# A change to a kernel

A Trainium2 kernel in Tile. Each change is traced through the code before it is run; then its result is given, and at the end why.

## The inputs

From the reference program:

~~~python
D_MODEL = 1024
BATCH = 1
SEQ = 512
DEPTH = 4
CHUNK = 64
QBLOCK = 128
ROPE_THETA = 10000.0
EPS = 1e-6
N_MIXERS = 3
N_A = (DEPTH + 2) // 3
N_B = (DEPTH + 1) // 3
N_C = DEPTH // 3
A_WIDTH = D_MODEL
CONV_WIDTH = 3
B_HEADS = 16
B_HEAD_DIM = 64
B_WIDTH = B_HEADS * B_HEAD_DIM
IDX_HEADS = 8
IDX_DIM = 64
IDX_ROPE_DIM = 32
TOPK_MAX = 256
B_IN_COLS = 4 * B_WIDTH + IDX_HEADS * IDX_DIM + IDX_DIM + IDX_HEADS
C_HEADS = 16
C_Q_LORA = 384
C_KV_LORA = 256
C_NOPE = 64
C_ROPE = 32
C_V = 64
C_QK = C_NOPE + C_ROPE
C_WIDTH = C_HEADS * C_V
C_IN_COLS = C_Q_LORA + C_KV_LORA + C_ROPE + C_WIDTH
DEPTH_2 = 1
CTX_LEN = 256
GRID_W = 64
NA_HEADS = 8
HEAD_DIM = 64
NA_WIDTH = NA_HEADS * HEAD_DIM
NA_WIN_ROWS = 8
NA_WIN_COLS = 16
GM_GROUPS = 8
GM_CHUNK = 128
GM_WIDTH = D_MODEL // 2
GM_GROUP_DIM = GM_WIDTH // GM_GROUPS
PEER_HEADS = 8
PEER_N_KEYS = 128
PEER_EXPERTS = PEER_N_KEYS * PEER_N_KEYS
PEER_TOPK = 16
PEER_QDIM = 256
PEER_HALF = PEER_QDIM // 2
PEER_BLOCK = 128
def setup_inputs(seed=0):
    out = dict(first_inputs(seed))
    for name, value in second_inputs(seed + 1).items():
        if name != "x":
            out[name + "_2"] = value
    return out
def setup_inputs(seed=0):
    import zlib
    import numpy as np
    out = dict(_drawn_inputs(seed))
    spreads = {}
    factors = {'a_conv_b': 2.838,
     'b_norm': 4.298,
     'b_q_norm': 8.0,
     'b_k_norm': 8.0,
     'c_norm': 8.0,
     'c_q_lat_norm': 8.0,
     'c_kv_lat_norm': 8.0,
     'c_q_norm': 8.0,
     'c_k_norm': 8.0,
     'ctx_2': 8.0,
     'c_ctx_2': 5.755,
     'ada_b_2': 4.896,
     'norm1_g_2': 28.963,
     'norm2_g_2': 200.0,
     'na_rpb_2': 200.0,
     'gm_ln_g_2': 200.0,
     'gm_bs_2': 64.0,
     'w_proj_a_2': 3.868,
     'final_g_2': 180.287,
     'peer_u_2': 2.773}
    for name, (base, spread) in spreads.items():
        noise = np.random.default_rng([zlib.crc32(name.encode()), seed]).standard_normal(out[name].shape)
        drawn = base * np.exp(spread * noise) if base else spread * noise
        out[name] = __import__('jax').numpy.asarray(drawn.astype(out[name].dtype))
    for name, factor in factors.items():
        out[name] = (out[name] * factor).astype(out[name].dtype)
    return out
~~~

## The kernel

This version passes the check below. Parts that the changes do not touch are left out, as marked.

~~~python
import itertools
import numpy as np
from contextlib import ExitStack, contextmanager
import concourse.bacc as bacc
import concourse.bass as bass
import concourse.tile as tile
from concourse import bass_utils, mybir
from concourse._compat import with_exitstack
F32 = mybir.dt.float32
F32R = mybir.dt.float32r
I32 = mybir.dt.int32
U32 = mybir.dt.uint32
AF = mybir.ActivationFunctionType
OP = mybir.AluOpType
# ... lines 15 to 17 left out
KD = 8
S = 512
NT = 4
# ... lines 21 to 29 left out
TD = 3
ND = 320
HALF = 64
# ... lines 33 to 35 left out
class Stream:
# ... lines 37 to 40 left out
        self.units, self.pos, self.loaded, self.split = units, 0, 0, 0
        self.al, self.asp = ahead_load, ahead_split
        self.r, self.hl = {}, {}
# ... lines 44 to 48 left out
            t = pool.tile([128, ap.shape[1]], F32, name="wraw")
# ... lines 50 to 54 left out
    def _split(self, upto):
        nc = self.nc
        while self.split < min(self.loaded, upto):
# ... lines 58 to 60 left out
            h = self.hi.tile([128, n], F32R, name="whi")
# ... lines 62 to 65 left out
            else:
                nc.vector.tensor_tensor(l, t, h.bitcast(F32), OP.subtract)
            self.hl[self.split] = (h, l)
            self.split += 1
    def next(self, key):
        assert self.units[self.pos][0] == key, (self.units[self.pos][0], key)
        self.pos += 1
        self.pump()
        return self.hl.pop(self.pos - 1)
@with_exitstack
def program(ctx, tc, A, out, upto=99, dbg=None):
    nc = tc.nc
    V, SC, G, PE = nc.vector, nc.scalar, nc.gpsimd, nc.tensor
    dbg = dbg or {}
    const = ctx.enter_context(tc.tile_pool(name="const", bufs=1))
    bigp = ctx.enter_context(tc.tile_pool(name="big", bufs=5))
    wraw = ctx.enter_context(tc.tile_pool(name="wraw", bufs=2))
    whi = ctx.enter_context(tc.tile_pool(name="whi", bufs=4))
    wlo = ctx.enter_context(tc.tile_pool(name="wlo", bufs=4))
    sm = ctx.enter_context(tc.tile_pool(name="sm", bufs=2))
    w2 = ctx.enter_context(tc.tile_pool(name="w2", bufs=8))
    psp = {}
    @contextmanager
    def layer_pools(l):
        g = 2 if l in (1, 2) else 3
        with tc.tile_pool(name=f"g{l}", bufs=g, space=PSUM) as psp["g"], tc.tile_pool(name=f"a{l}", bufs=8 - g, space=PSUM) as psp["a"]:
            with tc.tile_pool(name=f"layer{l}", bufs=1) as lp:
                yield lp
    dram = ctx.enter_context(tc.tile_pool(name="dram", bufs=1, space=bass.MemoryType.DRAM))
    def big(shape, dt, name):
        return bigp.tile(shape, dt, name=name, tag="big")
    def bank(shape=(128, S), pool="a"):
        return psp[pool].tile(list(shape), F32, name="bank" + pool, tag="bank" + pool)
    def gbank():
        return bank(pool="g")
    def tmp(shape, dt=F32, name="w2"):
        return w2.tile(shape, dt, name=name, tag="w2")
    ldp = ctx.enter_context(tc.tile_pool(name="ld", bufs=2))
    def loaded(src, shape=(128, S), pool=None):
        t = pool.tile(list(shape), F32, name="z") if pool else ldp.tile(list(shape), F32, name="ld", tag="ld")
        nc.sync.dma_start(t, src)
        return t
    units = []
    def plan(name, order=None):
        a = A[name]
        n = a.shape[0]
        for i in (order if order is not None else range(n)):
            units.append(((name, i), a[i]))
    plan("a_in0")
# ... lines 115 to 132 stand in the diff
    for m in range(NT):
        plan("w_k", [m])
        plan("w_v", [m])
    plan("w_g")
    for m in range(NT):
        for name in ("w_k", "w_v", "w_q"):
            plan(name, [m])
        plan("w_gates", [m - 1] if m else [])
    plan("w_gates", list(range(3, 16)))
    plan("w_p")
    plan("w_out")
    for m in range(0, 16, 2):
        plan("p_wq", [m, m + 1])
        if m >= 16 - 2 * EARLY:
            plan("p_u", [m // 2 - 8 + EARLY])
    plan("p_u", list(range(EARLY, AHEAD + MORE)))
    for i in range(128):
        plan("p_v", [i])
        if MORE <= i < 128 - AHEAD:
            plan("p_u", [i + AHEAD])
    W = Stream(nc, (wraw, whi, wlo), units, 4, 2)
    gains = const.tile([128, 53], F32, name="gains")
    nc.sync.dma_start(gains, A["gains"])
    x0 = big([128, KD, S], F32, "X")
    for n in range(4):
        nc.sync.dma_start(x0[:, 2 * n:2 * n + 2], A["xT"][:, 2 * n:2 * n + 2])
        if n < 2:
            W.al = n + 1
            W.pump()
    ident = const.tile([128, 128], F32, name="ident")
    nc.sync.dma_start(ident, A["ident"])
# ... lines 164 to 167 left out
    W.al = 4
    accp = ctx.enter_context(tc.tile_pool(name="acc", bufs=1))
    def rsqrt(v, n, name):
        y = sm.tile([128, n], F32, name="rs_y" + name)
        t = sm.tile([128, n], F32, name="rs_t" + name)
        V.tensor_scalar(y.bitcast(I32), v.bitcast(I32), -0.5, 1597463007.0, OP.mult, OP.add)
        for _ in range(3):
# ... lines 175 to 178 left out
    class Normed:
# ... lines 180 to 200 left out
        def form(self, k, ts=slice(None)):
# ... lines 202 to 207 left out
        def finish(self, row=True):
            nt = self.n // 128
            ps = bank()
            for t in range(nt):
                PE.matmul(ps[:, t:t + 1], self.acc[:, t * 128:(t + 1) * 128], ones, start=True, stop=True)
            v = sm.tile([128, nt], F32, name="nv")
            V.tensor_scalar(v, ps[:, :nt], 1.0 / D, EPS, OP.mult, OP.add)
            self.r = rsqrt(v, nt, "n")
            if row:
                pr = bank()
                for t in range(nt):
                    PE.transpose(pr[:, t * 128:(t + 1) * 128], self.r[:, t:t + 1].to_broadcast([128, 128]), ident)
                self.row = self.sums[1] if self.sums else accp.tile([128, self.n], F32, name="row", tag="acc")
                SC.activation(self.row, pr[:, :self.n], AF.Copy)
    def gemm_t(ps, w, xh, xl, kk, o=0, ks=None):
        h, l = w
        for k in ks or range(kk):
            a, b = (x[:, o + k * 128:o + (k + 1) * 128] for x in (h, l))
            PE.matmul(ps, a, xh[:, k, :], start=k == 0, stop=False)
            PE.matmul(ps, a, xl[:, k, :], start=False, stop=False)
            PE.matmul(ps, b, xh[:, k, :], start=False, stop=k == kk - 1)
    def gemm_pair(keys, nrm, mix):
        ws, ps = [W.next(k) for k in keys], [gbank() for _ in keys]
# ... lines 231 to 234 left out
    def split(src, h, l, scale=None):
        SC.activation(h, src, AF.Copy)
        V.tensor_tensor(l, src, h.bitcast(F32), OP.subtract)
    def short_conv(j, nrm, after, lp, src, dst, side):
# ... lines 239 to 241 left out
        OH = big([128, KD, S], F32R, "OH")
        OL = big([128, KD, S], F32R, "OL")
        nrm.finish(row=True)
# ... lines 245 to 278 left out
    def out_proj(name, oh, ol, after, src, dst, gate=None):
        for m in range(KD):
            w = W.next((name, m))
            xo = loaded(src[:, m, :])
            ps = gbank()
            gemm_t(ps, w, oh, ol, KD)
            x = xo if dst[1] else dst[0][:, m, :]
            if gate is None:
                V.tensor_tensor(x, ps, xo, OP.add)
            else:
                V.scalar_tensor_tensor(x, ps, gate[:, m:m + 1], xo, OP.mult, OP.add)
            if after is not None:
                after.add(m, x)
            if dst[1]:
                nc.sync.dma_start(dst[0][:, m, :], x)
# ... lines 294 to 296 left out
    def row(name):
# ... lines 298 to 323 left out
    def rope_tables(lp, half, lo, g=None, scale=1.0, name="", tiles=None):
        c, s = tiles or (lp.tile([128, NT, 2 * half], F32, name=name + x) for x in "cs")
        for a in range(2):
            d, o = slice(a * half, (a + 1) * half), slice((1 - a) * half, (2 - a) * half)
            sg = -1.0 if a == 0 else 1.0
            if g is None:
                V.tensor_scalar(c[:, :, d], trig[:, 0, :, lo:lo + half], scale, None, OP.mult)
                V.tensor_scalar(s[:, :, d], trig[:, 1, :, lo:lo + half], sg * scale, None, OP.mult)
            else:
                V.scalar_tensor_tensor(c[:, :, d], trig[:, 0, :, lo:lo + half], scale,
                                       g[:, None, d].to_broadcast([128, NT, half]), OP.mult, OP.mult)
                V.scalar_tensor_tensor(s[:, :, d], trig[:, 1, :, lo:lo + half], sg * scale,
# ... lines 336 to 355 left out
    def gemm_n(keys, c, kqs, xh, xl, evac, nt=NT):
        us = [W.next(k) for k in keys]
        blocks = [(h[:, q * c:(q + 1) * c], l[:, q * c:(q + 1) * c]) for (h, l), n in zip(us, kqs) for q in range(n)]
        for t in range(nt):
            ps = gbank()[:, :c]
            for k, (wh, wl) in enumerate(blocks):
# ... lines 362 to 364 left out
                PE.matmul(ps, b, wh, start=False, stop=k == len(blocks) - 1)
            evac(t, ps)
    def gemm_m(key, n, xh, xl, scale, out):
        h, l = W.next(key)
        ps = gbank()
        for k in range(KD):
            a, b = (x[:, k * n:(k + 1) * n] for x in (h, l))
            PE.matmul(ps[:n], a, xh[:, k, :], start=k == 0, stop=False)
            PE.matmul(ps[:n], a, xl[:, k, :], start=False, stop=False)
            PE.matmul(ps[:n], b, xh[:, k, :], start=False, stop=k == KD - 1)
        x = tmp([128, S])
        SC.activation(x[:n], ps[:n], AF.Copy)
        p = bank()
        for t in range(NT):
# ... lines 379 to 389 stand in the diff
        PE.matmul(o, q[0][qs], k[0][ks], start=True, stop=False)
        PE.matmul(o, q[0][qs], k[1][ks], start=False, stop=False)
        PE.matmul(o, q[1][qs], k[0][ks], start=False, stop=True)
    def dots_pair(os, q, k, qs, ks):
        for i, (x, y) in enumerate(((0, 0), (0, 1), (1, 0))):
            for a, o in enumerate(os):
                p = slice(64 * a, 64 * a + 64)
                PE.matmul(o, q[x][p, qs], k[y][p, ks], start=i == 0, stop=i == 2)
    class Fixed:
        def __init__(self, pool, **tiles):
            self.pool, self.tiles = pool, {n: itertools.cycle(t) for n, t in tiles.items()}
        def tile(self, shape, dt, name, bufs):
            if name not in self.tiles:
                return self.pool.tile(shape, dt, name=name, bufs=bufs)
            return next(self.tiles[name])
    chunk_mask = const.tile([128, S], F32, name="chunk_mask")
    V.memset(chunk_mask, 0.0)
    V.memset(chunk_mask[0:64, S - 64:], BIG)
    def softmax(lg, mask, p, rs):
        mn = sm.tile([128, 1], F32, name="mn", bufs=8)
# ... lines 410 to 483 stand in the diff
        V.tensor_copy(w, rs.rearrange("p a t -> p t a")[:, :, :, None].to_broadcast([128, NT, 2, 64]))
        p = bank()
# ... lines 486 to 502 stand in the diff
        QS = big([128, 4096], F32, "QS")
        QI = QS[:, :2048].rearrange("p (t d) -> p t d", t=NT)
        ci, si = rope_tables(lp, 16, 32, tiles=[QS[:, o:o + 128].rearrange("p (t d) -> p t d", t=NT) for o in (3744, 3872)])
        KI = QS[:, 2048:2048 + 544].rearrange("p (t d) -> p t d", t=NT)
        nrm.finish()
        def ev_qi(c):
            def evac(t, ps):
                x = QI[:, t, c * 256:(c + 1) * 256]
                SC.activation(x, ps, AF.Copy, scale=nrm.r[:, t:t + 1])
# ... lines 512 to 514 left out
        def ev_ki(t, ps):
            SC.activation(KI[:, t, 64:], ps, AF.Copy, scale=nrm.r[:, t:t + 1])
# ... lines 517 to 523 left out
        ki = pair_t(lambda t: KI[:, t, :128])
        masks = {0: chunk_mask[:, S - 128:]}
        score = {1: QS[:, 2592:2848], 2: QS[:, 2848:3232], 3: QS[:, 3232:3744]}
        for m in range(4):
            qi = pair_t(lambda t: QI[:, t, m * 128:(m + 1) * 128])
            for t in range(1, NT):
                n = 128 * (t + 1)
                for a in range(2):
                    h, pp = 2 * m + a, slice(64 * a, 64 * a + 64)
                    ps = bank()
                    dots(ps[:, :n], qi, ki, (pp, slice(t * 128, t * 128 + 128)), (pp, slice(0, n)))
                    rl = tmp([128, n])
                    SC.activation(rl, ps[:, :n], AF.Relu)
                    if h == 0:
                        V.tensor_scalar(score[t], rl, wi[:, t, h:h + 1], None, OP.mult)
                    else:
                        V.scalar_tensor_tensor(score[t], rl, wi[:, t, h:h + 1], score[t], OP.mult, OP.add)
        def topk(t):
            n = 128 * (t + 1)
            x = score[t]
            V.memset(x[0:64, n - 64:n], -3.0e38)
            for _ in range(16):
                m8 = sm.tile([128, 8], F32, name="m8")
# ... lines 547 to 549 left out
            masks[t] = x
        def project(s_):
            qk = []
            for j, (name, c, s) in enumerate((("q2", cq, sq_), ("k2", ck, sk))):
                ss = sm.tile([128, NT, 4], F32, name=f"ss{j}")
                x4 = lp.tile([128, NT, 256], F32, name=name, bufs=2)
                def evac(t, ps):
                    q2 = tmp([128, 4, 64])
                    SC.activation(x4[:, t], ps, AF.Copy, scale=nrm.r[:, t:t + 1])
                    SC.activation(q2.rearrange("p h d -> p (h d)"), ps, AF.Square, scale=nrm.r[:, t:t + 1])
                    V.tensor_reduce(ss[:, t], q2, AX.X, OP.add)
# ... lines 561 to 570 stand in the diff
            for i in range(2):
                for j, (x4, ss, c, s) in enumerate(qk):
                    h2 = slice(2 * i, 2 * i + 2)
                    x = x4.rearrange("p t (h d) -> p t h d", d=64)[:, :, h2]
                    rms = sm.tile([128, NT, 2], F32, name="rms")
                    V.tensor_scalar(rms, ss[:, :, h2], 1.0 / 64, EPS, OP.mult, OP.add)
                    r = rsqrt(rms.rearrange("p t h -> p (t h)"), 8, "h").rearrange("p (t h) -> p t h", h=2)
                    if j == 0:
                        f = r.rearrange("p t h -> p h t")
                        V.tensor_copy(rq[:, 0, h2], f)
                        V.tensor_scalar(rq[:, 1, h2], f, -1.0, None, OP.mult)
                    else:
                        V.tensor_tensor(x, x, r[:, :, :, None].to_broadcast([128, NT, 2, 64]), OP.mult)
# ... lines 584 to 608 stand in the diff
        topk(2)
# ... lines 610 to 616 stand in the diff
        CH, CL = C1[:, :5], C2[:, :5]
        cq, sq_ = rope_tables(lp, 16, 32, row("c_q")[:, 64:], -float(np.float32(96 ** -0.5)), "mq")
        ck, sk = rope_tables(lp, 16, 32, row("c_k")[:, 64:], 1.0, "mk")
        qg, gg = (lp.tile([96, 1], F32, name=n) for n in ("qg", "gg"))
        V.memset(gg, 1.0)
        for t, n in ((qg, "c_q"), (gg, "c_k")):
            nc.sync.dma_start(t[:64], A["rows"][0, ROWS[n][0]:ROWS[n][0] + 64, None])
        V.scalar_tensor_tensor(gg[:64], qg[:64], -float(np.float32(96 ** -0.5)), gg[:64], OP.mult, OP.mult)
        fac = lp.tile([128, 2, NT], F32, name="fac")
        nrm.finish()
        lat_ps = bank()
        for i, (m0, m1) in enumerate(((0, 3), (3, 5))):
            acc = tmp([128, S])
            for m in range(m0, m1):
                w = W.next(("c_lat", m))
                ps = gbank()
                gemm_t(ps, w, nrm.h, nrm.l, KD)
                g = gains[:, 32 + m:33 + m]
                SC.activation(CH[:, m], ps, AF.Copy, scale=g)
                V.scalar_tensor_tensor(CL[:, m], ps, g, CH[:, m].bitcast(F32), OP.mult, OP.subtract)
# ... lines 637 to 644 left out
        v8 = sm.tile([128, 2, NT], F32, name="v8")
        r2 = sm.tile([128, NT], F32, name="r2x")
        V.tensor_tensor(r2, nrm.r, nrm.r, OP.mult)
        for i, n in enumerate((384, 256)):
# ... lines 649 to 652 left out
        KR = lp.tile([128, NT, 32], F32, name="KR")
        kr2 = lp.tile([128, NT], F32, name="kr2")
        def ev_kr(t, ps):
            SC.activation(KR[:, t], ps, AF.Copy, scale=nrm.r[:, t:t + 1])
            q2 = sm.tile([128, 32], F32, name="krq")
            SC.activation(q2, KR[:, t], AF.Square, accum_out=kr2[:, t:t + 1])
            rope(KR[:, t, None, :], ck[:, t], sk[:, t], 16, 1)
        gemm_m(("c_kr", 0), 32, nrm.h, nrm.l, nrm.r, ev_kr)
        def project(g):
# ... lines 662 to 668 stand in the diff
                SC.activation(Q[:, t].rearrange("p h d -> p (h d)"), ps, AF.Copy, scale=fac[:, 0, t:t + 1])
                SC.activation(q2.rearrange("p h d -> p (h d)"), ps, AF.Square, scale=fac[:, 0, t:t + 1])
                V.tensor_reduce(ss[:, 0, t], q2, AX.X, OP.add)
            gemm_n([("c_uqa", g), ("c_uqb", g)], 384, (2, 1), CH[:, 0:3], CL[:, 0:3], ev_q)
            yield
            def ev_kv(t, ps):
                f = fac[:, 1, t:t + 1]
                ps = ps.rearrange("p (h d) -> p h d", d=128)
                q2 = tmp([128, 4, 64])
                SC.activation(q2, ps[:, :, :64], AF.Square, scale=f)
# ... lines 679 to 687 stand in the diff
            yield
            s_ = ss.rearrange("p a t h -> p (a t h)")
            V.tensor_scalar(s_, s_, 1.0 / 96, EPS, OP.mult, OP.add)
            r = rsqrt(s_, 32, "h").rearrange("p (a t h) -> p a t h", a=2, t=NT)
            V.tensor_copy(rq[:, 0], r[:, 0].rearrange("p t h -> p h t"))
            V.tensor_scalar(rq[:, 1], rq[:, 0], -1.0, None, OP.mult)
            for i in range(2):
                h2 = slice(2 * i, 2 * i + 2)
                def rb(a, n):
                    return r[:, a, :, h2, None].to_broadcast([128, NT, 2, n])
                rope4(Q[:, :, h2, 64:], cq, sq_, 16, 2)
                kn = K[:, :, h2, :64]
# ... lines 700 to 738 stand in the diff
        cbs = big([128, 2, D], F32, "cbs")
        for i, c in enumerate(("c", "c_ctx")[:n]):
            nc.sync.dma_start(cbs[:, i], A[c].to_broadcast([128, D]))
            SC.activation(cbs[:, i], cbs[:, i], AF.Silu)
        return cbs
    def ada_part(lp, n):
        w = lp.tile([128, D], F32, name="adaw", bufs=2)
        nc.sync.dma_start(w, A["ada_w"][n])
        c, k = divmod(n, KD)
        if c < 2:
            half = sm.tile([128, 2], F32, name="half")
# ... lines 750 to 766 left out
    def ctx_norm():
        raw = big([128, KD + 2, 256], F32, "ctx")
        nc.sync.dma_start(raw[:, :KD], A["ctxT"])
        HC = big([128, 2, KD, 256], F32R, "HC")
# ... lines 771 to 774 left out
        n.finish()
# ... lines 776 to 778 left out
    def second(nrm, after, lp, src, dst):
        def ctx_keys(w):
            pc = gbank()
            gemm_t(pc[:, :256], w, hc[0].h, hc[0].l, KD)
            CK = lp.tile([128, 2, 256], F32R, name="nck", bufs=NT)
            split(pc[:, :256], CK[:, 0], CK[:, 1])
            return CK
        def ctx_values(w):
# ... lines 787 to 793 left out
            CV = lp.tile([128, 256], F32, name="ncv", bufs=NT)
# ... lines 795 to 854 left out
        def project(m):
            KK, QQ = (lp.tile([128, 2, S], F32R, name=n, bufs=2) for n in ("kk", "qq"))
            VV = lp.tile([128, S], F32, name="vv", bufs=2)
            CK, CV = ctx[m]
            done[m] = [*((x[:, 0], x[:, 1]) for x in (QQ, KK)), VV, (CK[:, 0], CK[:, 1]), CV]
            w = W.next(("w_k", m))
            ps = gbank()
            gemm_t(ps, w, nrm.h, nrm.l, KD)
            x = cols_first(ps)
            for lo, n, to in ((56, 8, 0), (0, 56, 64)):
                h, l = (KK[:, i, to:to + 8 * n].rearrange("p (c r) -> p c r", r=8) for i in range(2))
                split(x[:, lo:lo + n], h, l)
            yield
            w = W.next(("w_v", m))
            ps = gbank()
            gemm_t(ps, w, nrm.h, nrm.l, KD)
            x = cols_first(ps)
            vt = tmp([128, S])
            for lo, n, to in ((56, 8, 0), (0, 56, 64)):
                SC.activation(vt[:, to:to + 8 * n].rearrange("p (c r) -> p c r", r=8), x[:, lo:lo + n], AF.Copy)
            p = bank()
            for b in range(NT):
                PE.transpose(p[:, b * 128:(b + 1) * 128], vt[:, b * 128:(b + 1) * 128], ident)
            SC.activation(VV, p, AF.Copy)
            yield
            w = W.next(("w_q", m))
            ps = gbank()
            gemm_t(ps, w, nrm.h, nrm.l, KD)
            x = cols_first(ps)
            h, l = (QQ[:, i].rearrange("p (c r) -> p c r", r=8) for i in range(2))
            SC.activation(h, x, AF.Copy, scale=0.125)
            V.scalar_tensor_tensor(l, x, 0.125, h.bitcast(F32), OP.mult, OP.subtract)
            yield
        bias = [lp.tile([128, S], F32, name=f"bias{i}") for i in range(2)]
# ... lines 889 to 891 left out
        done, P, rs, y = {}, {}, {}, {}
        def first(m, cb):
            QQ, KK, _, CK, _ = done[m]
            if cb == 0:
                rs[m] = sm.tile([128, 2, NT], F32, name="rs")
                P[m] = []
            lgs, qs = [bank(), bank()], slice(cb * 128, cb * 128 + 128)
            dots_pair([x[:, :256] for x in lgs], QQ, CK, qs, slice(0, 256))
            if cb < 3:
                dots_pair([x[:, 256:] for x in lgs], QQ, KK, qs, slice(cb * 128, cb * 128 + 256))
            else:
                dots_pair([x[:, 256:384] for x in lgs], QQ, KK, qs, slice(384, 512))
                dots_pair([x[:, 384:] for x in lgs], QQ, KK, qs, slice(0, 128))
            ps = [lp.tile([128, S], F32, name="np", bufs=4), tmp([128, S])]
            for a in range(2):
                bt = bias[count[0] % 2]
                count[0] += 1
                nc.sync.dma_start(bt[:, 256:], A["na_bias"][(2 * m + a) * 4 + cb])
                softmax(lgs[a], bt, ps[a], rs[m][:, a, cb:cb + 1])
            P[m].append(ps)
        def turned(m, j):
            _, _, VV, _, CV = done[m]
            if j < 2:
                cols = [(cb, j * 128) for cb in range(NT)]
                use = [(CV, j, (0, 512), (0, 512))]
            elif j == 2:
                cols = [(0, 256), (3, 384), (1, 384), (2, 256)]
                use = [(VV, 0, (0, 128), (0, 128)), (VV, 0, (384, 512), (128, 256)), (VV, 2, (128, 384), (256, 512))]
            else:
                cols = [(0, 384), (1, 256), (2, 384), (3, 256)]
                use = [(VV, 1, (0, 256), (0, 256)), (VV, 3, (256, 512), (256, 512))]
            turn = []
            for a in range(2):
                pt = bank()
                for i, (cb, c) in enumerate(cols):
                    PE.transpose(pt[:, i * 128:(i + 1) * 128], P[m][cb][a][:, c:c + 128], ident)
                turn.append(next(pts))
                if a:
                    V.tensor_copy(turn[a], pt)
                else:
                    SC.activation(turn[a], pt, AF.Copy)
            return use, turn
        def weighed(po, j, use, turn):
            for n, (v, b, o, c) in enumerate(use):
                for a in range(2):
                    d = b * 128 + 64 * a
                    PE.matmul(po[64 * a:64 * a + 64, slice(*o)], v[:, d:d + 64], turn[a][:, slice(*c)], start=j == 0,
                              stop=j == 3 and n == len(use) - 1)
        def second_(m):
            po, todo = gbank(), []
# ... lines 942 to 948 left out
            def finish():
                V.tensor_tensor(y_, y_, sums_inverse(rs.pop(m)), OP.mult)
                split(y_.rearrange("p (c r) -> p c r", r=8), cols_first(YS[0][:, 0, m]), cols_first(YS[0][:, 1, m]))
            return finish
        for _ in project(0):
# ... lines 954 to 959 left out
        def branch_gates(n):
# ... lines 961 to 963 left out
            s_ = tmp([128, S])
            SC.activation(s_, ps, AF.Sigmoid)
            nc.sync.dma_start(sg[n // 8, n % 8], s_)
        finish = None
        for m in range(NT):
            others = project(m + 1) if m + 1 < NT else iter(())
# ... lines 970 to 975 left out
            finish = second_(m)
# ... lines 977 to 982 left out
        for m in range(KD):
            w = W.next(("w_p", m))
            t_ = []
            for i in range(2):
                s_ = loaded(sg[i, m])
# ... lines 988 to 994 left out
    def peer(nrm, lp):
        W.more = lp
# ... lines 997 to 1001 left out
        NG = ND // 32
# ... lines 1003 to 1015 left out
        def s_part():
# ... lines 1017 to 1021 left out
            sg[i] = ldp.tile([128, ND], F32, name="park", tag="ld") if wait else sg_tile(i)
# ... lines 1023 to 1028 left out
        gate = lp.tile([128, 128], F32, name="gate")
# ... lines 1030 to 1034 left out
        bs, be = (lp.tile([128, 8, 16], F32, name=f"best{i}") for i in range(2))
        def choose(t, part=8):
            g = gate if t >= TD else lp.tile([128, 128], F32, name="g", tag="g")
            def candidates(h0):
# ... lines 1039 to 1042 left out
                for src, o in ((val[:, t, hs], cs[:, hs]), (ixf, ce[:, hs])):
                    at = 0
# ... lines 1045 to 1077 left out
        for m in range(16):
# ... lines 1079 to 1081 left out
            qs, keys = tmp([128, S]), loaded(A["p_keys"][m], (128, 128))
# ... lines 1083 to 1145 left out
        def gates():
            ready, steps = [], []
            for n in range(ND // 4):
                t, r = n // 32, n % 8
                if n % 32 == 0:
                    steps = []
                    if t < TD - 1:
                        g, steps = choose(t + 1)
                        steps.append(lambda g=g: columns(g))
                        if t == TD - 2:
                            steps.append(lambda g=g: halves(g))
                if r == 0:
                    st = big([128, 128, 32], F32, "stage")
                while len(ready) + n < min(n + 1 + LOOK, ND // 4):
                    ready.append(marks(len(ready) + n))
                oj, oi = ready.pop(0)
                ps = bank([128, 4, 128])
                for a in range(4):
                    PE.matmul(ps[:, a], oj[:, a], oi[:, a], start=True, stop=True)
                SC.activation(st[:, :, r * 4:r * 4 + 4], ps.rearrange("p t i -> p i t"), AF.Copy)
                if steps and r:
                    steps.pop(0)()
                if len(sg) < AHEAD + MORE - 6 and r in S_AT:
                    s_part()
                if r == 7:
                    to = gsp[:, :, n // 8] if n // 8 < NG - 1 else gsl
                    SC.dma_start(to.rearrange("c p x -> p c x"), st.rearrange("p (c i) t -> p c (i t)", i=4))
            assert not steps
            return st
# ... lines 1175 to 1189 left out
        _, steps = choose(TD)
        def hidden(two):
            for a in range(2):
                p = bank([128, 512])
                xs = [x[:, 4 * a:4 * a + 4, ND:ND + HALF] if two else x[:, 4 * a:4 * a + 4, ND + HALF:] for x in (nrm.h, nrm.l)]
                if two:
# ... lines 1196 to 1198 left out
                    xs = [y.rearrange("p k a t -> p k (a t)") for y in twice]
# ... lines 1200 to 1225 left out
        po = [[gbank() if b + 2 * a < 3 else bank() for b in range(2)] for a in range(TD)]
        def value_part(a, i, wx, w):
            ts = slice(a * 128, a * 128 + 128)
            parts = [x[:, ts] for x in wx[:2]] if a < TD - 1 else wx[2:]
            for b in range(2):
                ds = slice(b * 512, b * 512 + 512)
# ... lines 1232 to 1247 left out
        def final(t):
            y = big([128, 2, D], F32, "y")
            nc.sync.dma_start(y[:, 0], x4[t])
            for b in range(2):
                ds = slice(b * 512, b * 512 + 512)
                src = po[t][b] if t < TD else ysum[:, ds]
                if t == TD - 1:
                    SC.activation(y[:, 1, ds], src, AF.Copy)
                    src = bank()
# ... lines 1257 to 1269 left out
        step, used, held, fetched = 0, 0, [], []
# ... lines 1271 to 1350 left out
    nrm = Normed(gain(0))
# ... lines 1352 to 1355 left out
    for l in range(min(upto, 5)):
        after = Normed(gain(l + 1)) if l < 3 else None
        if l == 3:
            after = Normed(modg[:, 0], ada[:, 0])
        if l == 4:
            after = Normed(modg[:, 2], ada[:, 3])
        if l + 1 == upto and dbg:
            dst = (list(dbg.values())[0], True)
        elif l < 3:
            dst = (xd[l + 1], True)
        else:
            dst = (big([128, KD, S], F32, "X"), False)
        with layer_pools(l) as lp:
            layers[l](nrm, after, lp, xd[l], dst)
        nrm = after
# ... lines 1371 to 1475 left out
~~~

## The check

Each version is built for the chip and then run in the instruction-level simulator with its race detector on. The run must end, and the outputs must be finite and agree with the reference within bounds. A version can fail by a data race, a semaphore race, a deadlock, NaN or inf, wrong values, a read of memory that it has not written, or a refusal by the build. The simulator fills memory that was never written with NaN and refuses most reads of bytes that still belong to an earlier tile. Tile gives a tile its slot at its first write; tiles of one tag take their slots in the order in which the code first writes them, while other ready work may be reordered; a deadlock over slots is found when the kernel is built.

## Change 1, to the kernel above

~~~diff
--- before.py
+++ after.py
@@ -115,18 +115,18 @@
     plan("a_out0")
     plan("b_qi")
     plan("b_ki")
-    plan("b_z")
+    plan("b_z", list(range(4)))
     for s_ in range(4):
         for c in range(3):
             plan("b_in", [(4 * c + s_) * 2 + u for u in range(2)])
+    plan("b_z", list(range(4, 8)))
     plan("b_out")
     plan("c_lat")
     plan("c_kr")
-    plan("c_z")
-    for s_ in range(4):
-        plan("c_uqa", [s_])
-        plan("c_uqb", [s_])
-        plan("c_ukv", [s_])
+    for s_, z in enumerate((range(3), range(3, 8), (), ())):
+        for name in ("c_uqa", "c_uqb", "c_ukv"):
+            plan(name, [s_])
+        plan("c_z", z)
     plan("c_out")
     plan("a_in1")
     plan("a_out1")
@@ -379,11 +379,11 @@
             PE.transpose(p[:, t * n:(t + 1) * n], x[:n, t * 128:(t + 1) * 128], ident[:n, :n])
         for t in range(NT):
             out(t, p[:, t * n:(t + 1) * n])
-    def pair_t(src):
+    def pair_t(src, to=None):
         p = bank()
         for t in range(NT):
             PE.transpose(p[:, t * 128:(t + 1) * 128], src(t), ident)
-        h, l = tmp([128, S], F32R), tmp([128, S], F32R)
+        h, l = to or (tmp([128, S], F32R), tmp([128, S], F32R))
         split(p, h, l)
         return h, l
     def dots(o, q, k, qs, ks):
@@ -410,74 +410,79 @@
         V.tensor_tensor_reduce(p, lg, mask, 1.0, 0.0, OP.add, OP.max, mn)
         V.tensor_scalar(mn, mn, -1.0, None, OP.mult)
         SC.activation(p, p, AF.Exp, bias=mn, accum_out=rs)
-    def scores(at, q, k, qs, f, masks, rs):
-        banks = [bank() for _ in range(3)]
-        lg = {3: banks[0], 2: banks[1][:, :384], 0: banks[1][:, 384:], 1: banks[2][:, :256]}
-        P = {}
-        mn = sm.tile([128, NT], F32, name="mn4")
-        for t in lg:
-            dots(lg[t], q, k, (qs, slice(t * 128, t * 128 + 128)), (qs, slice(0, 128 * (t + 1))))
-        for t in lg:
-            P[t] = at.tile([128, 128 * (t + 1)], F32, name=f"p{t}", bufs=2)
-            V.tensor_tensor_reduce(P[t], lg[t], masks[t], 1.0, 0.0, OP.add, OP.min, mn[:, t:t + 1])
-        V.tensor_tensor(mn, mn, f[:, 0], OP.mult)
-        for t in lg:
-            SC.activation(P[t], P[t], AF.Exp, scale=f[:, 1, t:t + 1], bias=mn[:, t:t + 1], accum_out=rs[:, t:t + 1])
-        return P
-    def values(at, po, P, vh, vl):
-        todo = []
-        for n, blocks in enumerate(((0,), (1, 3), (2,), ())):
-            if blocks:
-                pt = bank()
-                at_, use = 0, []
-                for b in blocks:
+    def attention(at, parts, dot, v, factor, z, masks, outs, others):
+        P, rs, mn, todo = {}, {}, {}, []
+        def score(m, t):
+            if t == NT - 1:
+                rs[m] = sm.tile([128, 2, NT], F32, name="rs")
+                mn[m] = sm.tile([128, 2, NT], F32, name="mn8")
+            n = 128 * (t + 1)
+            lgs = [bank()[:, :n] for _ in range(2)]
+            dot(m, lgs, t)
+            for a in range(2):
+                P[m, a, t] = at.tile([128, n], F32, name=f"p{t}", bufs=2)
+                V.tensor_tensor_reduce(P[m, a, t], lgs[a], masks[t], 1.0, 0.0, OP.add, OP.min, mn[m][:, a, t:t + 1])
+            if t == 0:
+                f = factor(m)
+                V.tensor_tensor(mn[m], mn[m], f[:, 0], OP.mult)
+                for u in (0, 1, 3, 2):
+                    for a in range(2):
+                        p = P[m, a, u]
+                        SC.activation(p, p, AF.Exp, scale=f[:, 1, a, u:u + 1], bias=mn[m][:, a, u:u + 1],
+                                      accum_out=rs[m][:, a, u:u + 1])
+        def turned(m, n):
+            out = []
+            for a in range(2):
+                pt, at_, use = bank(), 0, []
+                for b in ((0,), (1, 3), (2,))[n]:
                     use.append((b, at_))
                     for t in range(b, NT):
-                        PE.transpose(pt[:, at_:at_ + 128], P[t][:, b * 128:(b + 1) * 128], ident)
+                        PE.transpose(pt[:, at_:at_ + 128], P[m, a, t][:, b * 128:(b + 1) * 128], ident)
                         at_ += 128
-                h, l = (at.tile([128, at_], F32R, name=f"{x}{n}", bufs=2) for x in "hl")
-                split(pt[:, :at_], h, l)
-                todo.append((use, h, l))
-            if len(todo) > 1 or not blocks:
-                use, h, l = todo.pop(0)
-                for b, o in use:
-                    c = slice(o, o + 128 * (NT - b))
-                    PE.matmul(po[:, b * 128:], vh(b), h[:, c], start=b == 0, stop=False)
-                    PE.matmul(po[:, b * 128:], vh(b), l[:, c], start=False, stop=False)
-                    PE.matmul(po[:, b * 128:], vl(b), h[:, c], start=False, stop=b == 2)
-    def attention(at, lp, parts, v, sz, masks, OH, OL, hook):
-        P, rs, y = {}, {}, {}
-        def first(m, a):
-            if a == 0:
-                rs[m] = sm.tile([128, 2, NT], F32, name="rs")
-            P[m, a] = scores(at, *ops.pop((m, a)), masks, rs[m][:, a])
-        def second(m, a):
-            if a == 0:
-                y[m] = lp.tile([128, S], F32, name="y")
-            r = slice(64 * a, 64 * a + 64)
-            po = bank()
-            vh, vl = (x[:, :, m % 2 * 128:m % 2 * 128 + 128] for x in v(m))
-            values(at, po, P.pop((m, a)), lambda b: vh[:, b], lambda b: vl[:, b])
-            SC.activation(y[m][r], po[r], AF.Copy)
-            if a == 1:
-                z = loaded(sz[m], pool=lp)
-                V.tensor_tensor(z, z, sums_inverse(rs.pop(m)), OP.mult)
-                V.tensor_tensor(z, y.pop(m), z, OP.mult)
-                split(z, OH[:, m, :], OL[:, m, :])
-        heads = [(m, a) for m in range(KD) for a in range(2)]
-        ops = {}
-        for n in range(-2, len(heads)):
-            if n + 2 < len(heads):
-                ops[heads[n + 2]] = parts(*heads[n + 2])
-            if 0 <= n + 1 < len(heads):
-                first(*heads[n + 1])
-            if n >= 0:
-                second(*heads[n])
-            hook(n)
-    def spare_of(OH, OL):
-        def at(g):
-            return [x[:, 6 - g % 2 * 2:8 - g % 2 * 2].rearrange("p a (t d) -> p (a t) d", d=256) for x in (OH, OL)]
-        return at
+                x = at.tile([128, at_], F32, name=f"t{n}", bufs=2)
+                if a:
+                    V.tensor_copy(x, pt[:, :at_])
+                else:
+                    SC.activation(x, pt[:, :at_], AF.Copy)
+                out.append(x)
+            return use, out
+        def weighed(m, po, use, xs):
+            for b, o in use:
+                for a in range(2):
+                    d = m % 2 * 128 + 64 * a
+                    PE.matmul(po[64 * a:64 * a + 64, b * 128:], v(m)[:, b, d:d + 64], xs[a][:, o:o + 128 * (NT - b)],
+                              start=b == 0, stop=b == 2)
+        def finish(m, y):
+            x = z(m)
+            V.tensor_tensor(x, x, sums_inverse(rs.pop(m)), OP.mult)
+            V.tensor_tensor(x, y, x, OP.mult)
+            split(x, *(o[:, m, :] for o in outs()))
+        def finish_last():
+            if todo:
+                finish(*todo.pop())
+        parts(0)
+        for t in (3, 2, 1, 0):
+            score(0, t)
+        for m in range(KD):
+            nxt = m + 1 if m + 1 < KD else None
+            if nxt:
+                parts(nxt)
+            finish_last()
+            for f in others(m):
+                f()
+            ts = [lambda t=t: score(nxt, t) for t in (3, 2, 1, 0)] if nxt else []
+            po, use = gbank(), []
+            for n in range(4):
+                if n < 3:
+                    use.append(turned(m, n))
+                if ts:
+                    ts.pop(0)()
+                if n:
+                    weighed(m, po, *use.pop(0))
+            y = tmp([128, S])
+            SC.activation(y, po, AF.Copy)
+            todo.append((m, y))
+        finish_last()
     def sums_inverse(rs):
         V.reciprocal(rs, rs)
         w = tmp([128, NT, 2, 64])
@@ -486,17 +491,13 @@
         for t in range(NT):
             PE.transpose(p[:, t * 128:(t + 1) * 128], w[:, t].rearrange("p a d -> p (a d)"), ident)
         return p
-    def gates_out(name, nrm):
-        sz = dram.tile([KD, 128, S], F32, name=name)
-        for m in range(KD):
-            w = W.next((name, m))
-            ps = gbank()
-            gemm_t(ps, w, nrm.h, nrm.l, KD)
-            z = tmp([128, S])
-            V.tensor_tensor(z, ps, nrm.row, OP.mult)
-            SC.activation(z, z, AF.Silu)
-            nc.sync.dma_start(sz[m], z)
-        return sz
+    def gate_of(name, nrm, m, z):
+        w = W.next((name, m))
+        ps = gbank()
+        gemm_t(ps, w, nrm.h, nrm.l, KD)
+        V.tensor_tensor(z, ps, nrm.row, OP.mult)
+        SC.activation(z, z, AF.Silu)
+        return z
     def dsa(nrm, after, lp, src, dst):
         cq, sq_ = rope_tables(lp, 32, 0, row("b_q"), -0.125, "rq")
         ck, sk = rope_tables(lp, 32, 0, row("b_k"), 1.0, "rk")
@@ -561,10 +562,9 @@
                 gemm_n([("b_in", (4 * j + s_) * 2 + u) for u in range(2)], 256, (4, 4), nrm.h, nrm.l, evac)
                 qk.append((x4, ss, c, s))
                 yield
-            v = spare(s_) if s_ < 3 else [lp.tile([128, NT, 256], F32R, name=f"v{x}") for x in "hl"]
+            v = lp.tile([128, NT, 256], F32, name="v", bufs=2)
             def evac(t, ps):
-                SC.activation(v[0][:, t], ps, AF.Copy, scale=nrm.r[:, t:t + 1])
-                V.scalar_tensor_tensor(v[1][:, t], ps, nrm.r[:, t:t + 1], v[0][:, t].bitcast(F32), OP.mult, OP.subtract)
+                SC.activation(v[:, t], ps, AF.Copy, scale=nrm.r[:, t:t + 1])
             gemm_n([("b_in", (8 + s_) * 2 + u) for u in range(2)], 256, (4, 4), nrm.h, nrm.l, evac)
             rq = sm.tile([128, 2, 4, NT], F32, name="rq", bufs=3)
             done[s_] = qk[0][0], qk[1][0], v, rq
@@ -584,25 +584,31 @@
                     rope4(x, c, s, 32, 2)
                 yield
         cur = {}
-        def parts(m, a):
+        def parts(m):
             s_, i = divmod(m, 2)
-            if a == 0:
-                q, k = done[s_][:2]
-                ds = slice(128 * i, 128 * i + 128)
-                cur[m] = pair_t(lambda t: q[:, t, ds]), pair_t(lambda t: k[:, t, ds])
-            return (*cur[m], slice(64 * a, 64 * a + 64), done[s_][3][:, :, 2 * i + a])
-        def hook(n):
-            if n in (2, 6):
-                step[0] = project((n + 6) // 4)
-            next(step[0], None)
-        step = [iter(())]
-        done = {}
-        at = Fixed(lp, p3=[QS[:, :512], QS[:, 512:1024]], p2=[QS[:, 1024:1408], QS[:, 1408:1792]],
-                   p1=[QS[:, 1792:2048], QS[:, 2048:2304]], p0=[QS[:, 2304:2432], QS[:, 2432:2560]])
-        sz = gates_out("b_z", nrm)
+            ds = slice(128 * i, 128 * i + 128)
+            cur[m] = [pair_t(lambda t: x[:, t, ds], [lp.tile([128, S], F32R, name=n + y) for y in "hl"])
+                      for n, x in zip("qk", done[s_])]
+        def dot(m, lgs, t):
+            dots_pair(lgs, *cur[m], slice(t * 128, t * 128 + 128), slice(0, 128 * (t + 1)))
+        def z_of(m):
+            return late[m] if m in late else loaded(sz[m])
+        def gate(m):
+            late[m] = gate_of("b_z", nrm, m, ldp.tile([128, S], F32, name="ld", tag="ld"))
+        def others(m):
+            if m in (0, 3):
+                step[0] = project(2 + m // 3)
+            n = (1, 1, 2, 2, 2, 0, 0, 0)[m]
+            return [lambda: next(step[0]) for _ in range(n)] + ([lambda: gate(m)] if m > 3 else [])
+        step, done, late = [None], {}, {}
+        QSP = {"p3": (0, 512), "p2": (1024, 384), "p1": (1792, 256), "p0": (2304, 128)}
+        at = Fixed(lp, **{n: [QS[:, o + j * w:o + (j + 1) * w] for j in range(2)] +
+                          [lp.tile([128, w], F32, name=f"{n}{j}") for j in range(2)] for n, (o, w) in QSP.items()})
+        sz = dram.tile([4, 128, S], F32, name="b_z")
+        for m in range(4):
+            nc.sync.dma_start(sz[m], gate_of("b_z", nrm, m, tmp([128, S])))
         OH = big([128, KD, S], F32R, "OH")
         OL = big([128, KD, S], F32R, "OL")
-        spare = spare_of(OH, OL)
         for _ in project(0):
             pass
         topk(1)
@@ -610,7 +616,8 @@
         topk(3)
         for _ in project(1):
             pass
-        attention(at, lp, parts, lambda m: done[m // 2][2], sz, masks, OH, OL, hook)
+        attention(at, parts, dot, lambda m: done[m // 2][2], lambda m: done[m // 2][3][:, :, m % 2 * 2:m % 2 * 2 + 2], z_of,
+                  masks, lambda: (OH, OL), others)
         out_proj("b_out", OH, OL, after, src, dst)
     def mla(nrm, after, lp, src, dst):
         C1, C2 = (big([128, 8, S], F32R, n) for n in ("CH", "CL"))
@@ -662,7 +669,7 @@
             qk = QK[:, :3072] if g % 2 else lp.tile([128, 3072], F32, name="mqk")
             qk = qk.rearrange("p (a t h d) -> p a t h d", a=2, t=NT, h=4)
             Q, K = qk[:, 0], qk[:, 1]
-            v = spare(g) if g < 3 else [x[:, 0:2].rearrange("p a (t d) -> p (a t) d", d=256) for x in (CH, CL)]
+            v = lp.tile([128, NT, 256], F32, name="v", bufs=2)
             ss = sm.tile([128, 2, NT, 4], F32, name="ssm")
             def ev_q(t, ps):
                 q2 = tmp([128, 4, 96])
@@ -679,9 +686,7 @@
                 V.tensor_reduce(ss[:, 1, t], q2, AX.X, OP.add)
                 V.tensor_scalar(ss[:, 1, t], ss[:, 1, t], kr2[:, t:t + 1], None, OP.add)
                 SC.activation(K[:, t, :, :64], ps[:, :, :64], AF.Copy, scale=f)
-                vh, vl = (x[:, t].rearrange("p (h d) -> p h d", d=64) for x in v)
-                SC.activation(vh, ps[:, :, 64:], AF.Copy, scale=f)
-                V.scalar_tensor_tensor(vl, ps[:, :, 64:], f, vh.bitcast(F32), OP.mult, OP.subtract)
+                SC.activation(v[:, t].rearrange("p (h d) -> p h d", d=64), ps[:, :, 64:], AF.Copy, scale=f)
             gemm_n([("c_ukv", g)], 512, (2,), CH[:, 3:5], CL[:, 3:5], ev_kv)
             rq = sm.tile([128, 2, 4, NT], F32, name="rq", bufs=3)
             done[g] = Q, K, v, rq
@@ -700,39 +705,65 @@
                 V.tensor_tensor(kn, kn, rb(1, 64), OP.mult)
                 V.tensor_tensor(K[:, :, h2, 64:], KR[:, :, None, :].to_broadcast([128, NT, 2, 32]), rb(1, 32), OP.mult)
                 yield
-        def parts(m, a):
+        cur = {}
+        def parts(m):
             g, i = divmod(m, 2)
-            out = []
-            for j, x in enumerate(done[g][:2]):
-                p = bank()
-                for t in range(NT):
-                    PE.transpose(p[:96, t * 128:(t + 1) * 128], x[:, t, 2 * i + a], ident)
-                h, l = (lp.tile([128, S], F32R, name="qk", bufs=8) for _ in range(2))
-                if j == 0:
-                    split(p[:96], h[:96], l[:96])
-                else:
-                    SC.activation(h[:96], p[:96], AF.Copy, scale=gg)
-                    V.scalar_tensor_tensor(l[:96], p[:96], gg, h[:96].bitcast(F32), OP.mult, OP.subtract)
-                out.append((h, l))
-            return (*out, slice(0, 96), done[g][3][:, :, 2 * i + a])
-        def hook(n):
-            if n in (-2, 2, 6):
-                step[0] = project((n + 6) // 4)
-            next(step[0], None)
-        step = [iter(())]
-        done = {}
+            for a in range(2):
+                out = []
+                for j, x in enumerate(done[g][:2]):
+                    p = bank()
+                    for t in range(NT):
+                        PE.transpose(p[:96, t * 128:(t + 1) * 128], x[:, t, 2 * i + a], ident)
+                    h, l = next(qk), next(qk)
+                    if j == 0:
+                        split(p[:96], h[:96], l[:96])
+                    else:
+                        SC.activation(h[:96], p[:96], AF.Copy, scale=gg)
+                        V.scalar_tensor_tensor(l[:96], p[:96], gg, h[:96].bitcast(F32), OP.mult, OP.subtract)
+                    out.append((h, l))
+                cur[m, a] = out
+        def dot(m, lgs, t):
+            for a in range(2):
+                dots(lgs[a], *cur[m, a], (slice(0, 96), slice(t * 128, t * 128 + 128)), (slice(0, 96), slice(0, 128 * (t + 1))))
+        sz = dram.tile([KD, 128, S], F32, name="c_z")
+        def gates(ms):
+            for m in ms:
+                nc.sync.dma_start(sz[m], gate_of("c_z", nrm, m, tmp([128, S])))
+        def outs():
+            if not out:
+                out.extend(big([128, KD, S], F32R, n) for n in ("OH", "OL"))
+            return out
+        def others(m):
+            if m == 0:
+                return [lambda: gates((6, 7))]
+            if m in (2, 4):
+                step = project(m // 2 + 1)
+                return [lambda: next(step)] * 4
+            return []
+        done, out = {}, []
         masks = {t: chunk_mask[:, S - 128 * (t + 1):] for t in range(NT)}
         QK = big([128, 4096], F32, "QK")
-        at = Fixed(lp, p3=[QK[:, 3072:3584], QK[:, 3584:]], h2=[C1[:, 5, :256], C1[:, 6, :256]], l2=[C1[:, 5, 256:], C1[:, 6, 256:]],
-                   h0=[C1[:, 7], C2[:, 5]], l0=[C2[:, 6], C2[:, 7]])
-        sz = gates_out("c_z", nrm)
-        OH = big([128, KD, S], F32R, "OH")
-        OL = big([128, KD, S], F32R, "OL")
-        spare = spare_of(OH, OL)
-        for _ in project(0):
+        at = Fixed(lp, p3=[QK[:, 3072:3584], QK[:, 3584:], *(lp.tile([128, S], F32, name=f"p3{j}") for j in range(2))],
+                   **{f"p{t}": [lp.tile([128, 128 * (t + 1)], F32, name=f"p{t}{j}") for j in range(4)] for t in range(3)})
+        qk = itertools.cycle([C[:, k] for C in (C1, C2) for k in (5, 6, 7)] +
+                             [lp.tile([128, S], F32R, name=f"qk{j}") for j in range(2)])
+        step = project(0)
+        next(step)
+        next(step)
+        gates((0, 1))
+        for _ in step:
             pass
-        attention(at, lp, parts, lambda m: done[m // 2][2], sz, masks, OH, OL, hook)
-        out_proj("c_out", OH, OL, after, src, dst)
+        gates((2,))
+        step = project(1)
+        next(step)
+        next(step)
+        gates((3, 4))
+        for _ in step:
+            pass
+        gates((5,))
+        attention(at, parts, dot, lambda m: done[m // 2][2], lambda m: done[m // 2][3][:, :, m % 2 * 2:m % 2 * 2 + 2],
+                  lambda m: loaded(sz[m]), masks, outs, others)
+        out_proj("c_out", *out, after, src, dst)
     ada = const.tile([128, 6, KD], F32, name="ada")
     adac = const.tile([128, 2, KD], F32, name="adac")
     def conditions(n):
~~~

### Trace

1. The diff, in order.
 - Plan: `b_z` 0..3 stay before `b_in`, 4..7 go after it; `c_z` is cut into `range(3)` after group 0 and `range(3, 8)` after group 1.
 - `pair_t` gains `to`.
 - `scores`/`values`/the old `attention`/`spare_of` become one `attention` (tags `p0..p3`, `t0..t2`, `rs`, `mn8`, `po` in the "g" banks).
 - `gates_out` becomes `gate_of`.
 - dsa: `v` is one F32 tile with bufs=2, operand tiles `qh ql kh kl`, late gates in `ld`.
 - mla: the same `v`, a cycle `qk` of eight operand tiles, lazy `OH`/`OL`, gates between projections.

2. Does the weight stream's assert `self.units[self.pos][0] == key` hold in dsa? Consumption: `gate_of("b_z", …)` for 0..3, then `project(0)` and `project(1)`, each taking c=0,1,2 with u=0,1. `project` yields after j=0, after j=1, after i=0 and after i=1, with the `v` gemm inside the third `next`. The counts `(1, 1, 2, 2, 2, 0, 0, 0)` give project(2) one, one and two steps at m=0,1,2, and project(3) two and two at m=3,4. At m=4 the steps precede `gate(4)` in the list, so b_z 4 follows the last b_in. Gates 5,6,7 follow, then b_out. This equals the plan, and no `next` runs past four yields.

3. The same for mla. Two `next` calls take uqa0, uqb0, ukv0; `gates((0, 1))`, then `gates((2,))`; two `next` calls take group 1; `gates((3, 4))`, `gates((5,))`; `others(0)` takes 6 and 7; project(2) runs at m=2 and project(3) at m=4, four steps each. The plan is uq0, z0-2, uq1, z3-7, uq2, uq3. They agree.

4. Are projected groups ready, and are old ones dead? `parts(4)` runs at m=3, after project(2) ended at m=2; `parts(6)` runs at m=5, after project(3) ended at m=4. dsa `q2` of group 2 first writes at m=0, after `parts(1)`, the last reader of group 0, at the top of that trip. `v` of group 2 is written at m=2, after `weighed(1)`; `v` of group 3 at m=4, after `weighed(3)`. mla `mqk` has one slot: group 2 writes it at m=2, and group 0 was last read by `parts(1)` at m=0. `QK[:, :3072]` of group 1 is last read by `parts(3)` at m=2 and rewritten at m=4. No slot is requested before its last reader stands in the code.

5. The probability tiles. `Fixed` cycles four views per name; each m takes two. m=0 takes 0,1; m=1 takes 2,3; m=2 takes 0,1 during trip m=1, where `ts` runs `score(2, 3)` after `turned(1, 0)`. `P[0]` was last read by `turned(0, 2)` in trip 0. At m=7 `ts` is empty. In QS the views end at 2304 + 2*128 = 2560, below the scores at 2592. QI and KI lie under them but were read earlier through the same tile, so Tile orders those writes.

6. The operand tiles. `parts(m+1)` rewrites `qh..kl` at the top of trip m; the readers, `score(m, …)`, ran in trip m-1. In mla the cycle has 3+3+2 = 8 entries and `parts` takes 2*2*2 = 8, so each m takes the whole cycle, again after the previous scores. `CH, CL = C1[:, :5], C2[:, :5]` leaves blocks 5..7 of both free, and the old h/l views there are gone.

7. PSUM groups. `weighed` takes b=0, then 1 and 3, then 2; `start=b == 0` covers columns 0..511 in partitions 64a..64a+63, and `stop=b == 2` comes last. The two halves use different quadrants. The Trainium skill says `first_mm` clears the bank only on the quadrants the matmul writes, so a=1's start leaves a=0's sum alone. `use` offsets: n=1 gives (1,0),(3,384); `xs[a][:, 384:512]` has 128 columns for b=3. Good.

8. Different row tiles in one bank? `dots_pair` uses rows 0-63 and 64-127, but `lgs` are two separate `bank()` tiles, so the row-tile collision on the PSUM page does not arise. `weighed` contracts over all 128 rows, so its pair differs in columns only. `po` is first written in `weighed`, after all gemms of `others`, so two "g" banks suffice. Up to four "a" banks are wanted by one turned/score pair, out of six, and each is evacuated at once.

9. Softmax state. `mn[m]` columns are all filled when t==0 arrives last. The factor slice is `[128, 2, 2, NT]`, so `f[:, 0]` matches `mn[m]`, and `f[:, 1, a, u:u + 1]` is the negated scale as before. `rs` has two slots: `finish(m-1)` stands before `score(m+1, 3)`. All eight columns are written by `accum_out` before the reciprocal.

10. Can the late gates still read `nrm.h`, `nrm.l` and `nrm.row`? The row shares the one-slot `acc` tag; the next norm's accumulator is fed by `after.add` in `out_proj`, behind gate 7. The body of `add` is left out. In mla the big slots are C1, C2, QK and apparently nrm's two halves, five in all; `outs()` first writes OH in `finish(0)` at m=1, after `gates((6, 7))` at m=0, so a slot can be released. A cycle would need OH before those gates; it is not.

11. `ld` has two slots. `late[4]` is written at m=4 after `finish(3)`, and read by `finish(4)` at m=5 before `gate(5)`. Both `sz` DRAM tiles are written for every index read through `loaded`. `y` in `w2` lives only until the next `finish_last`; between lie only a few `tmp` tiles, of eight slots.

12. Operands. `v` and `t*` are both F32, the pairing the existing `weighed` of `second` uses. `tensor_tensor_reduce` and `finish` each take one PSUM tensor input. GpSimd gets nothing new.

13. Space per partition. dsa: new p tiles 10 KiB, t tiles 10, operands 8, against the old h/l 20 and y/z 4; `v` stays 8: +4 KiB. mla: new 8+4+12+4+10 = 38 against 16+4+6+8 = 34: +4 KiB. Visible pools (big 80, weights at most about 40, w2 16, ld 4) plus dsa's 56 or so come near 196 before const, sm and acc, under roughly 208 usable. The exact total needs left-out lines, so this stays a residual risk.

14. Forecast: orders, slots and accumulation all close. The riskiest new access is the late gate's read of `nrm.h` and `nrm.row` during attention, closed by `outs()` being called lazily in mla and by `after.add` standing behind gate 7 in dsa. What remains is a build refusal over space in dsa. A pass is expected.

Verdict before the run: it passes the check (chance of passing: 77 in 100).

### Result

The version passed the check. It also gave the right result on a Trainium2 chip.

## Why change 1 passed

A near version deadlocked:

~~~text
DeadlockException: Deadlock detected!
Tile OH_6482 (needed by I-7116, InstActivation from kernel.py::237) is waiting for a slot of tag 'big' of pool 'big' (bufs=5); all of that tag's slots are held by CH_6151, CL_6152, QK_6481, XH_1874, XL_1875.
Tile ld_7388 (needed by I-7420, InstTensorTensor from kernel.py::508) is waiting for a slot of tag 'ld' (without tag= or offset=, a tile's tag is its name) of pool 'ld' (bufs=2); all of that tag's slots are held by ld_6867, ld_7072.
[cut]
~~~

From that version to this one (the hunks that bear on the fault; 4 others are left out):

~~~diff
--- before.py
+++ after.py
@@ -124,9 +124,8 @@
     plan("c_lat")
     plan("c_kr")
-    for m in range(-1, KD):
-        if m < 6 and m % 2 == 0 or m < 0:
-            for name in ("c_uqa", "c_uqb", "c_ukv"):
-                plan(name, [m // 2 + 1])
-        plan("c_z", [m] if m >= 0 else [])
+    for s_, z in enumerate((range(3), range(3, 8), (), ())):
+        for name in ("c_uqa", "c_uqb", "c_ukv"):
+            plan(name, [s_])
+        plan("c_z", z)
     plan("c_out")
     plan("a_in1")
@@ -454,35 +453,24 @@
                     PE.matmul(po[64 * a:64 * a + 64, b * 128:], v(m)[:, b, d:d + 64], xs[a][:, o:o + 128 * (NT - b)],
                               start=b == 0, stop=b == 2)
-        def finish(m, po):
+        def finish(m, y):
             x = z(m)
             V.tensor_tensor(x, x, sums_inverse(rs.pop(m)), OP.mult)
-            V.tensor_tensor(x, po, x, OP.mult)
-            split(x, OH[:, m, :], OL[:, m, :])
+            V.tensor_tensor(x, y, x, OP.mult)
+            split(x, *(o[:, m, :] for o in outs()))
         def finish_last():
             if todo:
                 finish(*todo.pop())
         parts(0)
-        if ahead:
-            for t in (3, 2, 1, 0):
-                score(0, t)
+        for t in (3, 2, 1, 0):
+            score(0, t)
         for m in range(KD):
             nxt = m + 1 if m + 1 < KD else None
-            if ahead:
-                if nxt:
-                    parts(nxt)
-                finish_last()
-                for f in others(m):
-                    f()
-                ts = [lambda t=t: score(nxt, t) for t in (3, 2, 1, 0)] if nxt else []
-            else:
-                for t in (3, 2, 1, 0):
-                    score(m, t)
-                for f in others(m):
-                    f()
-                finish_last()
-                if nxt:
-                    parts(nxt)
-                ts = []
-            po, use = bank(), []
+            if nxt:
+                parts(nxt)
+            finish_last()
+            for f in others(m):
+                f()
+            ts = [lambda t=t: score(nxt, t) for t in (3, 2, 1, 0)] if nxt else []
+            po, use = gbank(), []
             for n in range(4):
                 if n < 3:
@@ -736,21 +726,43 @@
             for a in range(2):
                 dots(lgs[a], *cur[m, a], (slice(0, 96), slice(t * 128, t * 128 + 128)), (slice(0, 96), slice(0, 128 * (t + 1))))
-        def gate(m):
-            gates[m] = gate_of("c_z", nrm, m, ldp.tile([128, S], F32, name="ld", tag="ld"))
+        sz = dram.tile([KD, 128, S], F32, name="c_z")
+        def gates(ms):
+            for m in ms:
+                nc.sync.dma_start(sz[m], gate_of("c_z", nrm, m, tmp([128, S])))
+        def outs():
+            if not out:
+                out.extend(big([128, KD, S], F32R, n) for n in ("OH", "OL"))
+            return out
         def others(m):
-            if m % 2 == 0 and m < 6:
-                step[0] = project(m // 2 + 1)
-            return [lambda: next(step[0], None) for _ in range(2)] + [lambda: gate(m)]
-        step, done, gates = [iter(())], {}, {}
+            if m == 0:
+                return [lambda: gates((6, 7))]
+            if m in (2, 4):
+                step = project(m // 2 + 1)
+                return [lambda: next(step)] * 4
+            return []
+        done, out = {}, []
         masks = {t: chunk_mask[:, S - 128 * (t + 1):] for t in range(NT)}
         QK = big([128, 4096], F32, "QK")
-        at = Fixed(lp, p3=[QK[:, 3072:3584], QK[:, 3584:]])
-        OH = big([128, KD, S], F32R, "OH")
-        OL = big([128, KD, S], F32R, "OL")
-        for _ in project(0):
+        at = Fixed(lp, p3=[QK[:, 3072:3584], QK[:, 3584:], *(lp.tile([128, S], F32, name=f"p3{j}") for j in range(2))],
+                   **{f"p{t}": [lp.tile([128, 128 * (t + 1)], F32, name=f"p{t}{j}") for j in range(4)] for t in range(3)})
+        qk = itertools.cycle([C[:, k] for C in (C1, C2) for k in (5, 6, 7)] +
+                             [lp.tile([128, S], F32R, name=f"qk{j}") for j in range(2)])
+        step = project(0)
+        next(step)
+        next(step)
+        gates((0, 1))
+        for _ in step:
             pass
+        gates((2,))
+        step = project(1)
+        next(step)
+        next(step)
+        gates((3, 4))
+        for _ in step:
+            pass
+        gates((5,))
         attention(at, parts, dot, lambda m: done[m // 2][2], lambda m: done[m // 2][3][:, :, m % 2 * 2:m % 2 * 2 + 2],
-                  gates.get, masks, OH, OL, others, False)
-        out_proj("c_out", OH, OL, after, src, dst)
+                  lambda m: loaded(sz[m]), masks, outs, others)
+        out_proj("c_out", *out, after, src, dst)
     ada = const.tile([128, 6, KD], F32, name="ada")
     adac = const.tile([128, 2, KD], F32, name="adac")
~~~

The change could most easily have broken at the `big` tag in `mla`. All five slots are full when the first output is written: the near version's message lists CH, CL, QK, XH and XL. OH must wait until XH or XL, the normed halves, has no reader left. The last readers are the `c_z` gates, through `gemm_t(ps, w, nrm.h, nrm.l, KD)`.

The near version ran `gate(m)` inside trip m, yet `finish(0)` in trip 1 already did `split(x, OH[:, m, :], OL[:, m, :])`. OH waited for readers of gates 2 to 7. Those gates wrote into the two `ld` slots, likely still held by gates 0 and 1. Gate 0's slot could be freed only after the split that was waiting for OH. The message prints both waits; which gate owns which `ld` tile is likely, not named.

Here `gates((0, 1))`, `gates((2,))`, `gates((3, 4))` and `gates((5,))` stand before `attention`. `others(0)` adds `gates((6, 7))`, and `finish(0)` first runs in trip 1. Each gate goes through a `tmp` tile to DRAM by `nc.sync.dma_start(sz[m], ...)`, so none waits on an `ld` slot. XH and XL are dead before OH asks. The check above states that a tile takes its slot at its first write; Tile releases a tile only after all its accessors, and the message names the tiles that still hold the slots.

The trace in hindsight. The forecast was right, by step 10: the gates stand before the first write of OH, with five `big` tiles held. Its "apparently nrm's two halves" was a guess; the near version's message names XH and XL as the other two holders, which fits it, though the lines that create them are left out.

Step 14 is false in "closed by `outs()` being called lazily in mla": a tile takes its slot at its first write, so the moment of the `tile()` call closes nothing. The near version also first wrote OH in `finish(0)`. The earlier gates close it.

Step 13's sums recount to +4 KiB in each layer; its total rested on left-out lines, and the build settles that doubt. Step 12's F32 pairing rested on `pts`, whose tiles are left out.

To carry over. When work that reads old tiles is moved later in a layer whose slots of a tag are all taken, check that its last read stands before the first write of the next tile of that tag, and that it needs no slot freed by that write. Where the `tile()` call stands does not matter.
